# A change to a kernel

A Trainium2 kernel in Tile. Each change is traced through the code before it is run; then its result is given, and at the end why.

## The inputs

From the reference program:

~~~python
D_MODEL = 1024
BATCH = 1
SEQ = 256
DEPTH = 2
A_HEADS = 4
A_KEY_DIM = 128
A_VAL_DIM = 128
A_KEY_WIDTH = A_HEADS * A_KEY_DIM
A_WIDTH = A_HEADS * A_VAL_DIM
HGRN_CHUNK = 64
B_WIDTH = D_MODEL - A_WIDTH
B_BLOCKS = 8
B_BLOCK_DIM = B_WIDTH // B_BLOCKS
B_CONV = 4
RG_C = 8.0
C_HEADS = 16
C_HEAD_DIM = D_MODEL // C_HEADS
Q_BLOCK = 128
D_FF = 2816
FFN_CONV = 3
EPS = 1e-6
N_EVEN = (DEPTH + 1) // 2
N_ODD = DEPTH // 2
EVEN_SIZES = (A_KEY_WIDTH, A_KEY_WIDTH, A_WIDTH, A_WIDTH, B_WIDTH, B_WIDTH)
EVEN_IN = sum(EVEN_SIZES)
ODD_SIZES = (D_MODEL, D_MODEL, D_MODEL, C_HEADS)
ODD_IN = sum(ODD_SIZES)
N_MIXERS = 2
N_EVEN_2 = (DEPTH + 1) // 2
N_ODD_2 = DEPTH // 2
MLA_HEADS = 16
QK_NOPE = 64
QK_ROPE = 32
V_DIM = 64
Q_LORA = 384
KV_LORA = 256
MLA_IN = Q_LORA + KV_LORA + QK_ROPE
ROPE_THETA = 10000.0
NEG_INF = -1e30
S5_GROUP = 16
S5_GROUPS = D_MODEL // S5_GROUP
S5_STATE = 64
DT_MIN = 0.001
DT_MAX = 0.1
N_EXPERTS = 8
TOP_K = 2
D_FF_EXPERT = 3584
def setup_inputs(seed=0):
    out = dict(first_inputs(seed))
    for name, value in second_inputs(seed + 1).items():
        if name != "x":
            out[name + "_2"] = value
    return out
def setup_inputs(seed=0):
    import zlib
    import numpy as np
    out = dict(_drawn_inputs(seed))
    spreads = {}
    factors = {'hgrn_lb_logits': 4.924,
     'rg_ba': 8.0,
     'rg_bx': 8.0,
     'ffn_conv_b': 3.364,
     'mix_norm_2': 2.893,
     'mla_q_norm_2': 8.0,
     'mla_kv_norm_2': 5.224,
     's5_lambda_re_2': 64.0,
     's5_lambda_im_2': 26.824,
     's5_log_dt_2': 39.2,
     's5_b_re_2': 59.384,
     's5_b_im_2': 50.248,
     's5_c_re_2': 29.936,
     's5_c_im_2': 51.24,
     'ffn_norm_2': 3.825}
    for name, (base, spread) in spreads.items():
        noise = np.random.default_rng([zlib.crc32(name.encode()), seed]).standard_normal(out[name].shape)
        drawn = base * np.exp(spread * noise) if base else spread * noise
        out[name] = __import__('jax').numpy.asarray(drawn.astype(out[name].dtype))
    for name, factor in factors.items():
        out[name] = (out[name] * factor).astype(out[name].dtype)
    return out
~~~

## The kernel

This version passes the check below. Parts that the changes do not touch are left out, as marked.

~~~python
import math
from contextlib import ExitStack
import numpy as np
import concourse.bass as bass
import concourse.bacc as _bacc
import concourse.tile as tile
from concourse import mybir
from concourse.bass_utils import run_bass_kernel_spmd
F32 = mybir.dt.float32
F32R = mybir.dt.float32r
BF16 = mybir.dt.bfloat16
I32 = mybir.dt.int32
# ... lines 13 to 17 left out
P = 128
T = 256
D = 1024
KC = D // P
# ... lines 22 to 41 left out
class _Pack:
    def __init__(self):
        self.parts, self.at, self.n = [], {}, 0
# ... lines 45 to 47 left out
        self.at[name] = (self.n, a.shape[1])
# ... lines 49 to 52 left out
def _kpc(w, c):
    k, n = w.shape
    return np.ascontiguousarray(w.reshape(k // P, P, n // c, c).transpose(2, 1, 0, 3))
# ... lines 56 to 68 left out
def layout(I):
    o = {}
    o["xT"] = np.ascontiguousarray(I["x"][0].T.reshape(KC, P, T).transpose(1, 0, 2))
    pk = _Pack()
# ... lines 73 to 96 left out
    pk.add("lre", half(I["s5_lambda_re_2"][0]))
    pk.add("lim", half(I["s5_lambda_im_2"][0]))
    pk.add("ldt", half(np.broadcast_to(I["s5_log_dt_2"][0][:, None], (64, 64))))
    o["pk"] = pk.array()
# ... lines 101 to 114 left out
    o["w_ev"] = _kpc(np.concatenate(order, axis=1), 256)
# ... lines 116 to 122 left out
    o["w_ov"] = _kpc(w[:, 2048:3072], 256)
    o["w_of"] = _kpc(w[:, 3072:], 16)[0]
    o["w_oo"] = _rows(I["odd_w_out"][0], 2)
    w = I["mla_w_in_2"][0]
    o["w_mi"] = _kpc(w[:, :512], 256)
    o["w_mi2"] = _kpc(w[:, 512:], 160)[0]
    w = I["mla_w_uq_2"][0].reshape(384, 16, 96)
    w = np.concatenate(
        [w[:, :, 64:80].reshape(384, 256), w[:, :, 80:].reshape(384, 256), w[:, :, :64].reshape(384, 1024)], axis=1
    )
    o["w_uq"] = _kpc(w, 512)
    w = I["mla_w_ukv_2"][0].reshape(256, 16, 2, 64).transpose(0, 2, 1, 3).reshape(256, 2048)
    o["w_ukv"] = _kpc(w, 1024)
    o["w_mo"] = _rows(I["mla_w_o_2"][0], 2)
    o["w_su"] = _pairs(I["ffn_w_gate_2"][0], I["ffn_w_up_2"][0])
    o["w_sd"] = _rows(I["ffn_w_down_2"][0], 2)
    o["w_s5"] = _kpc(I["s5_w_in_2"][0], 256)
    w = I["s5_w_glu_2"][0]
    o["w_gl"] = _pairs(w[:, :D], w[:, D:])
    bc = np.stack(
# ... lines 143 to 150 left out
    bc = bc.reshape(4, 8, 4, P, 16).transpose(1, 3, 0, 2, 4)
    o["s5bc"] = np.ascontiguousarray(bc.reshape(8, P, 4, 64))
    o["w_rt"] = np.ascontiguousarray(I["moe_w_router_2"][0].reshape(KC, P, 8).transpose(1, 0, 2))
    gu = np.empty((8, 7, 2, 2, P, 4, 512), np.float32)
    for t, n in enumerate(("moe_w_gate_2", "moe_w_up_2")):
        gu[:, :, t] = I[n][0].reshape(8, 2, 4, P, 7, 512).transpose(0, 4, 1, 3, 2, 5)
    o["w_me"] = gu
# ... lines 158 to 163 stand in the diff
        self.pk_at, self.cst_at = pk_at, cst_at
        nc = self.nc
# ... lines 166 to 173 stand in the diff
        self.ps_g = pool("ps_g", 2, space=PSUM)
        self.ps_m = pool("ps_m", 2, space=PSUM)
        self.x = self.big.tile([P, KC, T], F32, tag="x", name="x")
        nc.sync.dma_start(self.x, i["xT"])
        self.pkt = self.cp.tile(list(i["pk"].shape), F32, name="pkt")
        nc.sync.dma_start(self.pkt, i["pk"])
        self.cstt = self.cp.tile(list(i["cst"].shape), F32, name="cstt")
        nc.sync.dma_start(self.cstt, i["cst"])
        self.ident = self.c("ident")
        self.ones = self.cp.tile([P, P], F32, name="ones")
        nc.vector.memset(self.ones, 1.0)
        self.n = 0
        self.identb = self.cp.tile([P, P], BF16, name="identb")
        nc.vector.tensor_copy(self.identb, self.ident)
        self.amask = self.cp.tile([P, P], BF16, name="amask")
        nc.vector.tensor_copy(self.amask, self.c("amask"))
# ... lines 190 to 198 left out
    def tl(self, pool, tag, shape, dt=F32, bufs=None):
        return pool.tile(shape, dt, tag=tag, name=self.nm(tag), bufs=bufs)
    def dump(self, name, ap):
        if name in self.dbg:
            self.nc.sync.dma_start(self.dbg[name], ap)
    def mm(self, out, lhsT, rhs, start, stop):
        self.nc.tensor.matmul(out, lhsT, rhs, start=start, stop=stop)
    def weights(self, view):
        nc = self.nc
# ... lines 208 to 230 stand in the diff
        self.mm(out, ah, bl, False, False)
        self.mm(out, al, bh, False, stop)
    def fm_tile(self, w, x, ms, kc=KC):
        ps = self.tl(self.ps_g, "g", [P, len(ms), T])
        for n, m in enumerate(ms):
            for k in range(kc):
                self.mm3(
                    ps[:, n, :],
                    (m(w[0], k), m(w[1], k)),
                    (x[0][:, k, :], x[1][:, k, :]),
                    k == 0,
                    k == kc - 1,
                )
        return ps
    def split(self, hi, lo, src):
        self.nc.scalar.activation(hi, src, AF.Copy)
        self.nc.vector.tensor_sub(lo, src, hi.bitcast(F32))
    def xpair(self, tag, n=KC):
        hi = self.tl(self.act, "xh", [P, n, T], F32R)
        lo = self.tl(self.act, "xl", [P, n, T], F32R)
        return hi, lo
    def rsqrt(self, src, width, shape):
        nc = self.nc
        v = self.tl(self.tmp, "rs_v", shape)
        nc.vector.tensor_scalar(v, src, 1.0 / width, EPS, op0=ALU.mult, op1=ALU.add)
        y = self.tl(self.tmp, "rs_y", shape)
        s = self.tl(self.tmp, "rs_s", shape, I32)
        nc.vector.tensor_scalar(s, v.bitcast(I32), 1, None, op0=ALU.logical_shift_right)
        nc.vector.tensor_scalar(y.bitcast(I32), s, -1.0, 1597463007.0, op0=ALU.mult, op1=ALU.add)
        t = self.tl(self.tmp, "rs_t", shape)
# ... lines 261 to 271 left out
    def rstd_rows(self, ps, width):
# ... lines 273 to 275 left out
        bc = self.tl(self.ps_m, "m", [P, T])
# ... lines 277 to 282 left out
    def prenorm(self, gain, sums=None):
        nc = self.nc
        if sums is None:
            sums = self.tl(self.ps_m, "m", [P, 2])
# ... lines 287 to 289 left out
        hi, lo = self.xpair("h")
# ... lines 291 to 295 left out
    def postnorm_add(self, acc, gain):
        with self.tc.tile_pool(name="pn", bufs=1) as pn:
            return self.postnorm_add_(pn, acc, gain)
    def postnorm_add_(self, pn, acc, gain):
        nc = self.nc
        sums = self.tl(self.ps_m, "m", [P, 2])
        mg = self.tl(pn, "mg", [P, KC, T])
        for c in range(KC):
            src = acc[c // 2][:, c % 2, :]
# ... lines 305 to 326 left out
    def even_block(self):
        with self.tc.tile_pool(name="ev", bufs=1) as ev:
            acc = self.even_mix(ev)
        return self.postnorm_add(acc, "ng01")
    def even_mix(self, ev, l=0):
        nc = self.nc
        i = self.i
        tmp = self.tmp
        S = [P, 4, T]
# ... lines 336 to 354 left out
        sp = self.tl(tmp, "sp", [P, 4])
# ... lines 356 to 359 left out
        nc.vector.tensor_tensor(sp, sp, z, op=ALU.add)
        nc.vector.tensor_scalar(sp, sp, 8.0, None, op0=ALU.mult)
# ... lines 362 to 372 left out
        for t in range(2):
            ps = fm(t)
            sg = self.tl(ev, "sg2", [P, 2, T], bufs=2)
# ... lines 376 to 406 left out
        for t in range(2):
            ps = fm(4 + t)
            sg = self.tl(ev, "sg2", [P, 2, T], bufs=2)
# ... lines 410 to 435 left out
        th = self.tl(ev, "e4", S, bufs=11)
# ... lines 437 to 440 left out
        nc.vector.tensor_scalar(rc, th, 1.0, None, op0=ALU.add)
        nc.vector.reciprocal(rc, rc)
        nc.vector.tensor_tensor(th, th, rc, op=ALU.mult)
        nc.scalar.activation(th, th, AF.Sqrt, scale=2.0)
        nc.vector.tensor_tensor(ig, ig, xf, op=ALU.mult)
        nc.vector.tensor_tensor(ig, ig, th, op=ALU.mult)
# ... lines 447 to 489 left out
        st = self.tl(ev, "hst", [P, 3, 4, P])
# ... lines 491 to 508 left out
        on = self.tl(ev, "e4", [P, 2, 4, P], bufs=11)
# ... lines 510 to 533 left out
        acc = self.acc_banks()
# ... lines 535 to 550 left out
    def ffn(self, h, w_up, w_down, act, side=()):
        i = self.i
        side = list(side)
        with self.tc.tile_pool(name="ff", bufs=2) as ff:
            acc = self.acc_banks()
            held = {}
            def downs(t):
                w = self.weights(i[w_down][t])
                for kk in range(2):
                    j = 2 * t + kk
                    a = held.pop(j)
                    for m in range(KC):
                        self.mm3(
                            acc[m // 2][:, m % 2, :],
                            tuple(x[:, kk, m * P : (m + 1) * P] for x in w),
                            a,
                            j == 0 and m % 2 == 0,
                            j == NFF - 1 and m % 2 == 1,
                        )
            for j in range(NFF):
                w = self.weights(i[w_up][j])
                ps = self.fm_tile(w, h, [lambda t, k, m=m: t[:, k, m, :] for m in range(2)])
                ge = act(ff, j, ps)
                ah = self.tl(ff, "ah", [P, T], F32R, bufs=4)
                al = self.tl(ff, "al", [P, T], F32R, bufs=4)
                self.split(ah, al, ge)
                held[j] = (ah, al)
                if side and j % 2 == 0:
                    side.pop(0)()
                if j >= 3 and j % 2 == 1:
                    downs((j - 3) // 2)
            downs(NFF // 2 - 1)
        return acc
    def conv_ffn(self, l, sums, side=()):
        nc = self.nc
        def act(ff, j, ps):
            hc = self.tl(ff, "hc", [P, 2, T])
            for m in range(2):
                c = j + NFF * m
                nc.scalar.activation(
                    hc[:, m, :], ps[:, m, :], AF.Identity, bias=self.g("fcb%d" % l, c), scale=self.g("fcw%d2" % l, c)
                )
                for s in (1, 2):
                    nc.vector.scalar_tensor_tensor(
                        hc[:, m, s:],
                        ps[:, m, : T - s],
                        self.g("fcw%d%d" % (l, 2 - s), c),
                        hc[:, m, s:],
                        op0=ALU.mult,
                        op1=ALU.add,
                    )
            ge = self.tl(ff, "ge", [P, T])
            nc.scalar.activation(ge, hc[:, 0, :], AF.Gelu_apprx_tanh)
            nc.vector.tensor_tensor(ge, ge, hc[:, 1, :], op=ALU.mult)
            return ge
# ... lines 606 to 612 stand in the diff
            nc.scalar.activation(ge, ps[:, 0, :], AF.Silu)
# ... lines 614 to 620 stand in the diff
        s2 = self.tl(self.ps_m, "m", [P, 2])
        for c in range(KC):
            nc.vector.tensor_tensor(self.x[:, c, :], self.x[:, c, :], acc[c // 2][:, c % 2, :], op=ALU.add)
            self.sq_sum(s2, self.x[:, c, :], c == 0, c == KC - 1)
        return s2
    def attend(self, ap, qa, ka, vt, kd, hd, po):
        nc = self.nc
        sc = self.tl(self.ps_m, "m", [P, 384])
        q, k = qa[:kd, hd, :], ka[:kd, hd, :]
        self.mm(sc[:, 0:128], q[:, 0:128], k[:, 0:128], True, False)
        self.mm(sc[:, 0:128], self.identb, self.amask, False, True)
        self.mm(sc[:, 128:384], q[:, 128:256], k, True, False)
        self.mm(sc[:, 256:384], self.identb, self.amask, False, True)
        mx = self.tl(ap, "mx", [P, 2])
        nc.vector.reduce_max(mx[:, 0:1], sc[:, 0:128], axis=AX.X)
        nc.vector.reduce_max(mx[:, 1:2], sc[:, 128:384], axis=AX.X)
# ... lines 637 to 645 left out
        pt = self.tl(self.ps_m, "m", [P, 384])
        for b, t in ((0, 0), (1, 1), (2, 1)):
            self.mm(pt[:, b * P : (b + 1) * P], p[:, b * P : (b + 1) * P], dg[:, t, :], True, True)
        pts = self.tl(ap, "pts", [P, 384])
        nc.scalar.activation(pts, pt, AF.Copy)
        r = slice(64 * (hd % 2), 64 * (hd % 2) + 64)
        self.mm(po[r, :], vt[:, 0, hd * 64 : hd * 64 + 64], pts[:, 0:256], True, False)
        self.mm(po[r, 128:256], vt[:, 1, hd * 64 : hd * 64 + 64], pts[:, 256:384], False, True)
# ... lines 654 to 662 left out
    def fox(self, sums):
# ... lines 664 to 666 left out
        with self.tc.tile_pool(name="fx", bufs=2) as ap:
# ... lines 668 to 676 left out
            S = [16, T]
# ... lines 678 to 710 left out
            acc = self.acc_banks()
# ... lines 712 to 725 left out
    def rint_sub(self, out, v, t):
        nc = self.nc
        M = 12582912.0
        nc.vector.tensor_scalar(t, v, M, M, op0=ALU.add, op1=ALU.subtract)
        nc.vector.tensor_tensor(out, v, t, op=ALU.subtract)
    def turns(self, out, ang, shape, hi_terms=4, lo_terms=3):
        nc = self.nc
        mk = lambda n, dt=F32: self.tl(self.tmp, "tn" + n, shape, dt, bufs=1)
        hi, lo, v, t, f = mk("h"), mk("l"), mk("v"), mk("t"), mk("f")
        nc.vector.tensor_scalar(hi.bitcast(I32), ang.bitcast(I32), -4096, None, op0=ALU.bitwise_and)
        nc.vector.tensor_tensor(lo, ang, hi, op=ALU.subtract)
        cs = INV2PI_PARTS
        nc.vector.memset(out, 0.0)
        for src, k in [(hi, c) for c in cs[:hi_terms]] + [(lo, c) for c in cs[:lo_terms]]:
# ... lines 740 to 743 left out
    def sin_cos(self, sn, cs, trn, shape):
        nc = self.nc
        v = self.tl(self.tmp, "tnv", shape, bufs=1)
        t = self.tl(self.tmp, "tnt", shape, bufs=1)
        nc.scalar.activation(sn, trn, AF.Sin, scale=TWO_PI)
        nc.vector.tensor_scalar(v, trn, 0.25, None, op0=ALU.add)
        self.rint_sub(v, v, t)
        nc.scalar.activation(cs, v, AF.Sin, scale=TWO_PI)
    def rope_tables(self):
        nc = self.nc
        tmp = self.tmp
# ... lines 755 to 778 left out
    def rotate(self, ap, n, rows, a, b, oa, ob, scale):
        nc = self.nc
        S = [rows, n, T]
        sn, cs = (t[:rows].rearrange("p (o t) -> p o t", o=1).to_broadcast(S) for t in self.rope)
        t1 = self.tl(ap, "rt1", S, bufs=1)
        t2 = self.tl(ap, "rt2", S, bufs=1)
        nc.vector.scalar_tensor_tensor(t1, a, scale, cs, op0=ALU.mult, op1=ALU.mult)
        nc.vector.scalar_tensor_tensor(t2, b, scale, sn, op0=ALU.mult, op1=ALU.mult)
        nc.vector.tensor_tensor(oa, t1, t2, op=ALU.subtract)
        nc.vector.scalar_tensor_tensor(t1, b, scale, cs, op0=ALU.mult, op1=ALU.mult)
        nc.vector.scalar_tensor_tensor(t2, a, scale, sn, op0=ALU.mult, op1=ALU.mult)
        nc.vector.tensor_tensor(ob, t1, t2, op=ALU.add)
    def mla(self, sums):
# ... lines 792 to 795 left out
        with self.tc.tile_pool(name="ml", bufs=2) as ap:
# ... lines 797 to 803 left out
            def lat(ps, m):
                if m < 3:
                    self.sq_sum(sq, ps, m == 0, m == 2)
                    nc.scalar.activation(cg[:, m, :], ps, AF.Copy, scale=self.g("qn", m))
                else:
                    self.sq_sum(skv, ps, m == 3, m == 4)
                    nc.scalar.activation(cg[:, m, :], ps, AF.Copy, scale=self.g("kvn", m - 3))
            for t in range(2):
                w = self.weights(i["w_mi"][t])
                ps = self.fm_tile(w, h, [lambda t, k, m=m: t[:, k, m * P : (m + 1) * P] for m in range(2)])
                for m in range(2):
                    lat(ps[:, m, :], 2 * t + m)
            w = self.weights(i["w_mi2"])
            ps = self.fm_tile(w, h, [lambda t, k: t[:, k, 0:P]])
            lat(ps[:, 0, :], 4)
            kp = self.tl(self.ps_g, "g", [32, T])
            for k in range(KC):
                self.mm3(kp, tuple(a[:, k, P:160] for a in w), tuple(a[:, k, :] for a in h), k == 0, k == KC - 1)
            kps = self.tl(ap, "kps", [32, T], bufs=1)
            nc.vector.tensor_copy(kps, kp)
            kd1 = self.tc.dram_tile([32, T], F32, name="kpe1")
# ... lines 825 to 829 left out
            kd2 = self.tc.dram_tile([16, 2, T], F32, name="kpe2")
            nc.sync.dma_start(kd2, kro)
            for b in range(2):
                nc.sync.dma_start(
                    ka[64 + 16 * b : 80 + 16 * b],
                    kd2[:, b, :].rearrange("r (o t) -> r o t", o=1).to_broadcast([16, 16, T]),
                )
            for sums_, m0, n, wid in ((sq, 0, 3, 384), (skv, 3, 2, 256)):
                rb = self.rstd_rows(sums_, wid)
                S = [P, n, T]
                hh = cg[:, m0 : m0 + n, :]
                nc.vector.tensor_tensor(hh, hh, rb.rearrange("p (o t) -> p o t", o=1).to_broadcast(S), op=ALU.mult)
                self.split(c[0][:, m0 : m0 + n, :], c[1][:, m0 : m0 + n, :], hh)
            w = self.weights(i["w_uq"][0])
            ms = lambda r: [lambda t, k, m=m: t[:, k, m * P : (m + 1) * P] for m in r]
            pa = self.fm_tile(w, c, ms((0, 1)), 3)
            pb = self.fm_tile(w, c, ms((2, 3)), 3)
            ab = self.tl(ap, "cg", [P, 2, 2, T], bufs=2)
            nc.scalar.activation(ab[:, 0], pa, AF.Copy)
            nc.scalar.activation(ab[:, 1], pb, AF.Copy)
            ro = self.tl(ap, "cg", [P, 2, 2, T], bufs=2)
            for a in range(2):
                x = slice(a, a + 1)
                self.rotate(ap, 1, P, ab[:, 0, x], ab[:, 1, x], ro[:, 0, x], ro[:, 1, x], scale)
            qd = self.tc.dram_tile([P, 2, 2, T], F32, name="qpe")
            nc.sync.dma_start(qd, ro)
            for b in range(2):
                for a in range(2):
                    nc.sync.dma_start(
                        qa[64 + 16 * b : 80 + 16 * b, 8 * a : 8 * a + 8, :],
                        qd[:, b, a, :].rearrange("(h r) t -> r h t", r=16),
                    )
            ckv = tuple(t[:, 3:5, :] for t in c)
            w = self.weights(i["w_ukv"][1])
            for n in range(2):
                for tt in range(2):
                    ps = self.tl(self.ps_g, "g", [P, 512])
                    for k in range(2):
                        self.mm3(
                            ps,
                            tuple(a[:, k, tt * P : (tt + 1) * P] for a in ckv),
                            tuple(a[:, k, n * 512 : (n + 1) * 512] for a in w),
                            k == 0,
                            k == 1,
                        )
                    nc.vector.tensor_copy(vt[:, tt, n * 512 : (n + 1) * 512], ps)
            o = self.xpair("att")
            acc = self.acc_banks()
            wk = self.weights(i["w_ukv"][0])
            for t in range(4):
                if t % 2 == 0:
                    wq = self.weights(i["w_uq"][1 + t // 2])
                pq = self.fm_tile(wq, c, ms((2 * t % 4, 2 * t % 4 + 1)), 3)
                pk = self.fm_tile(wk, ckv, ms((2 * t, 2 * t + 1)), 2)
                for m in range(2):
                    for b in range(2):
                        hd = 4 * t + 2 * m + b
                        nc.scalar.activation(qa[0:64, hd, :], pq[64 * b : 64 * b + 64, m, :], AF.Copy, scale=scale)
                        nc.vector.tensor_copy(ka[0:64, hd, :], pk[64 * b : 64 * b + 64, m, :])
            for j in range(KC):
                self.attend_pair(ap, qa, ka, vt, 96, j, o)
                if j % 2 == 1:
                    self.out_proj(acc, "w_mo", o, j // 2)
        return self.plain_add(acc)
    def acc_exp(self, out, v, shape):
        nc = self.nc
        mk = lambda n, dt=F32: self.tl(self.tmp, "ex" + n, shape, dt, bufs=1)
        n, r, t, p = mk("n"), mk("r"), mk("t"), mk("p", I32)
# ... lines 898 to 900 left out
        nc.vector.tensor_scalar(n, n, M, None, op0=ALU.subtract)
# ... lines 902 to 909 left out
    def cmul(self, outr, outi, ar, ai, br, bi, shape, pool, conj=False):
        nc = self.nc
        t1 = self.tl(pool, "cm1", shape)
        t2 = self.tl(pool, "cm2", shape)
        nc.vector.tensor_tensor(t1, ar, br, op=ALU.mult)
        nc.vector.tensor_tensor(t2, ai, bi, op=ALU.mult)
        nc.vector.tensor_tensor(outr, t1, t2, op=ALU.add if conj else ALU.subtract)
        t3 = self.tl(pool, "cm1", shape)
        t4 = self.tl(pool, "cm2", shape)
        nc.vector.tensor_tensor(t3, ai, br, op=ALU.mult)
        nc.vector.tensor_tensor(t4, ar, bi, op=ALU.mult)
        nc.vector.tensor_tensor(outi, t3, t4, op=ALU.subtract if conj else ALU.add)
    def s5_coeffs(self):
        nc = self.nc
        S = [P, 32]
        mk = lambda n: self.tl(self.tmp, "s5" + n, S, bufs=1)
# ... lines 926 to 931 stand in the diff
        nc.vector.tensor_tensor(v, lr, dt, op=ALU.mult)
        self.acc_exp(mag, v, S)
        nc.vector.tensor_tensor(v, li, dt, op=ALU.mult)
        self.turns(th, v, S)
        self.sin_cos(sc[:, 0, :], sc[:, 1, :], th, S)
        a = self.apow
        nc.vector.tensor_tensor(a[:, 0, 0, :], mag, sc[:, 1, :], op=ALU.mult)
        nc.vector.tensor_tensor(a[:, 0, 1, :], mag, sc[:, 0, :], op=ALU.mult)
        for k in range(3):
            x = (a[:, k, 0, :], a[:, k, 1, :])
            self.cmul(a[:, k + 1, 0, :], a[:, k + 1, 1, :], *x, *x, S, self.tmp)
        den, am = mk("den"), mk("am")
        nc.vector.tensor_tensor(den, lr, lr, op=ALU.mult)
        nc.vector.tensor_tensor(v, li, li, op=ALU.mult)
        nc.vector.tensor_tensor(den, den, v, op=ALU.add)
        nc.vector.reciprocal(den, den)
        nc.vector.tensor_scalar(am, a[:, 0, 0, :], 1.0, None, op0=ALU.subtract)
# ... lines 949 to 962 stand in the diff
        bc = self.tl(pool, "bc", [P, 4, 4, 16])
        nc.gpsimd.dma_start(bc.rearrange("p a j h -> p a (j h)"), self.i["s5bc"][c])
        def co(t, n, parts=slice(0, P)):
            rows = parts.stop - parts.start
            return t[parts, j].rearrange("p (j o) -> p j o", o=1).to_broadcast([rows, 4, n])
# ... lines 968 to 970 left out
        self.cmul(
            gr[:, :, 7, :], gi[:, :, 7, :], co(self.gam[:, 0, :], 16), co(self.gam[:, 1, :], 16), bc[:, 0], bc[:, 1], [P, 4, 16], pool
# ... lines 973 to 975 left out
        for ri, t in ((0, gr), (1, gi)):
            for b in range(2):
                r = slice(64 * b, 64 * b + 64)
                nc.gpsimd.tensor_copy(bd[r, ri, :, b, :], t[r, :, 7, :])
        for k, (dst, src) in enumerate(((slice(6, 7), slice(7, 8)), (slice(4, 6), slice(6, 8)), (slice(0, 4), slice(4, 8)))):
            n = 16 << k
            self.cmul(
# ... lines 983 to 986 left out
                fl(gr[:, :, src, :]),
                fl(gi[:, :, src, :]),
# ... lines 989 to 993 left out
        nc.gpsimd.tensor_copy(hr[:, :, 0, :], bc[:, 2])
        nc.gpsimd.tensor_scalar(hn[:, :, 0, :], bc[:, 3], -1.0, None, op0=ALU.mult)
        for k, dst, src in ((0, slice(1, 2), slice(0, 1)), (1, slice(2, 4), slice(0, 2)), (2, slice(4, 8), slice(0, 4)), (3, slice(8, 9), slice(0, 1))):
            n = 16 * (dst.stop - dst.start)
            self.cmul(
                fl(hr[:, :, dst, :]),
                fl(hn[:, :, dst, :]),
                fl(hr[:, :, src, :]),
                fl(hn[:, :, src, :]),
# ... lines 1003 to 1008 left out
        ps = self.tl(self.ps_m, "m", [P, P])
        for jj in range(4):
            r = slice(32 * jj, 32 * jj + 32)
            self.mm(ps[r, :], bd[:, 0, jj].rearrange("p a b -> p (a b)"), hr[:, jj, 0:8, :].rearrange("p a b -> p (a b)"), True, False)
            self.mm(ps[r, :], bd[:, 1, jj].rearrange("p a b -> p (a b)"), hn[:, jj, 0:8, :].rearrange("p a b -> p (a b)"), False, True)
        nc.scalar.activation(self.kk[:, c, :], ps, AF.Copy)
        ets = self.tl(pool, "ets", [P, 4, 2, P])
        for q in range(2):
            ps = self.tl(self.ps_m, "m", [P, 2, 2, P])
            for jj in range(2):
                for ri, t in ((0, gr), (1, gi)):
                    nc.tensor.transpose(ps[:, jj, ri, :], t[:, 2 * q + jj].rearrange("p a b -> p (a b)"), self.ident)
            nc.scalar.activation(ets[:, 2 * q : 2 * q + 2], ps, AF.Copy)
        nc.gpsimd.dma_start(self.et[c], ets)
        nc.gpsimd.dma_start(self.fd[c][:, 0], hr[:, :, 1:9, :].rearrange("p j k h -> p j (k h)"))
        nc.gpsimd.dma_start(self.fd[c][:, 1], hn[:, :, 1:9, :].rearrange("p j k h -> p j (k h)"))
    def s5(self, sums):
        nc = self.nc
        i = self.i
# ... lines 1028 to 1046 stand in the diff
                        U[16 * s : 16 * s + 16],
# ... lines 1048 to 1073 stand in the diff
                    W,
                    self.kk[:, c, :].rearrange("p (k x o) -> p k x o", k=8, x=1).to_broadcast([P, 8, 8, 16]),
                    self.c("gmask").rearrange("p (x g o) -> p x g o", x=1, g=8).to_broadcast([P, 8, 8, 16]),
                    op=ALU.mult,
                )
                W = W.rearrange("p k g o -> p k (g o)")
                nc.vector.scalar_tensor_tensor(
                    W[:, 0, :], self.ident, self.g("s5d", c), W[:, 0, :], op0=ALU.mult, op1=ALU.add
                )
                uc = u[:, c].rearrange("p s n -> p (s n)")
                if c % 2 == 0:
# ... lines 1085 to 1135 stand in the diff
                ps = self.fm_tile(w, (yh, yl), [lambda t, k, m=m: t[:, k, m, :] for m in range(2)])
                sg = self.tl(sp, "sg", [P, T])
                nc.scalar.activation(sg, ps[:, 1, :], AF.Sigmoid)
                nc.vector.tensor_tensor(sg, sg, ps[:, 0, :], op=ALU.mult)
                nc.vector.tensor_tensor(self.x[:, j, :], self.x[:, j, :], sg, op=ALU.add)
                self.sq_sum(s2, self.x[:, j, :], j == 0, j == KC - 1)
        return s2
    def route(self, mp, sums):
        nc = self.nc
        rb = self.rstd_rows(sums, D)
        h = self.tl(mp, "y", [P, KC, T], bufs=1)
        wr = self.tl(mp, "wr", [P, KC, 8], bufs=1)
        nc.sync.dma_start(wr, self.i["w_rt"])
        for c in range(KC):
            nc.vector.scalar_tensor_tensor(h[:, c, :], self.x[:, c, :], self.g("ffnn1", c), rb, op0=ALU.mult, op1=ALU.mult)
        lg = self.tl(mp, "lg", [P, 2, 8], bufs=1)
        ps = self.tl(self.ps_g, "g", [P, 2, 8])
        for t in range(2):
            for c in range(KC):
                self.mm(ps[:, t, :], h[:, c, t * P : (t + 1) * P], wr[:, c, :], c == 0, c == KC - 1)
# ... lines 1156 to 1159 left out
        for t in range(2):
            for q in range(2):
                for src in (h, self.x):
                    ps = self.tl(self.ps_g, "g", [P, 4, P])
                    for c in range(4):
                        nc.tensor.transpose(ps[:, c, :], src[:, 4 * q + c, t * P : (t + 1) * P], self.ident)
                    fl = ps.rearrange("p a b -> p (a b)")
                    sl = slice(512 * q, 512 * q + 512)
                    if src is h:
# ... lines 1169 to 1171 left out
        S = [P, 2, 8]
        mk = lambda n, s=S: self.tl(mp, "rt" + n, s, bufs=1)
        eq, oh1, oh2, lg2 = mk("eq"), mk("o1"), mk("o2"), mk("l2")
        m, ix = mk("m", [P, 2, 2]), mk("ix", [P, 2, 1])
# ... lines 1176 to 1197 left out
        ps = self.tl(self.ps_g, "g", [P, 3, 8])
# ... lines 1199 to 1219 left out
        for part, src in enumerate((hh, hl)):
# ... lines 1221 to 1232 left out
        ps = self.tl(self.ps_m, "m", [P, 3, P])
# ... lines 1234 to 1242 left out
    def expert_ffn(self, mp, e, xg, hooks):
        nc = self.nc
        i = self.i
        py = [self.tl(self.ps_g, "g", [P, 512]) for _ in range(2)]
# ... lines 1247 to 1261 left out
        for c in range(7):
# ... lines 1263 to 1286 left out
            th = self.tl(mp, "th", [P, 4, P], F32R)
# ... lines 1288 to 1310 left out
    def experts(self, mp, base, r):
# ... lines 1312 to 1314 left out
        for e in range(8):
# ... lines 1316 to 1319 left out
            if e < 7:
                hooks[4] = lambda e=e: nxt.append(self.expert_gather(mp, e + 1, base, r))
            py = self.expert_ffn(mp, e, g[0], hooks)
            pend = (self.expert_gate(mp, py, g[2]), g[1])
# ... lines 1324 to 1326 left out
    def moe(self, sums, out):
        nc = self.nc
        with self.tc.tile_pool(name="moe", bufs=2) as mp:
            r = self.route(mp, sums)
# ... lines 1331 to 1336 left out
            nc.sync.dma_start(fg, self.i["fng"].to_broadcast([P, D]))
# ... lines 1338 to 1343 left out
                nc.vector.scalar_tensor_tensor(xo[:, t, :], xo[:, t, :], rr[:, t : t + 1], fg, op0=ALU.mult, op1=ALU.mult)
            nc.sync.dma_start(out.rearrange("(t p) d -> p t d", p=P), xo)
def dense(n, tc, upto):
    s = n.even_block()
# ... lines 1348 to 1355 stand in the diff
    s = n.fox(s)
# ... lines 1357 to 1363 stand in the diff
    s = n.mla(s)
# ... lines 1365 to 1375 stand in the diff
    with ExitStack() as ctx:
        n = Net(ctx, tc, i, out, pk_at, cst_at, dbg or {})
        with tc.tile_pool(name="act", bufs=2) as n.act:
            s = dense(n, tc, upto)
        if upto >= 7:
            n.moe(s, out)
def kernel(**I):
    I = {k: np.asarray(v) for k, v in I.items()}
    arrays, pk_at, cst_at = layout(I)
    nc = _bacc.Bacc("TRN2", target_bir_lowering=False, num_devices=1)
    ins = {
        k: nc.dram_tensor(k, list(v.shape), mybir.dt.from_np(v.dtype), kind="ExternalInput").ap() for k, v in arrays.items()
# ... lines 1388 to 1395 left out
~~~

## The check

Each version is built for the chip and then run in the instruction-level simulator with its race detector on. The run must end, and the outputs must be finite and agree with the reference within bounds. A version can fail by a data race, a semaphore race, a deadlock, NaN or inf, wrong values, a read of memory that it has not written, or a refusal by the build. The simulator fills memory that was never written with NaN and refuses most reads of bytes that still belong to an earlier tile. Tile gives a tile its slot at its first write; tiles of one tag take their slots in the order in which the code first writes them, while other ready work may be reordered; a deadlock over slots is found when the kernel is built.

## Change 1, to the kernel above

~~~diff
--- before.py
+++ after.py
@@ -130,9 +130,11 @@
     w = np.concatenate(
         [w[:, :, 64:80].reshape(384, 256), w[:, :, 80:].reshape(384, 256), w[:, :, :64].reshape(384, 1024)], axis=1
     )
-    o["w_uq"] = _kpc(w, 512)
+    o["w_uqr"] = _kpc(w[:, :512], 512)[0]
+    o["w_uqn"] = _kpc(w[:, 512:], 256)
     w = I["mla_w_ukv_2"][0].reshape(256, 16, 2, 64).transpose(0, 2, 1, 3).reshape(256, 2048)
-    o["w_ukv"] = _kpc(w, 1024)
+    o["w_uk"] = _kpc(w[:, :1024], 256)
+    o["w_uv"] = _kpc(w[:, 1024:], 512)
     o["w_mo"] = _rows(I["mla_w_o_2"][0], 2)
     o["w_su"] = _pairs(I["ffn_w_gate_2"][0], I["ffn_w_up_2"][0])
     o["w_sd"] = _rows(I["ffn_w_down_2"][0], 2)
@@ -158,6 +160,12 @@
     o["w_md"] = np.ascontiguousarray(I["moe_w_down_2"][0].reshape(8, 14, 2, P, D).transpose(0, 1, 3, 2, 4))
     o["fng"] = I["final_norm_2"].reshape(1, D)
     return o, pk.at, cst.at
+class _Pieces:
+    def __init__(self, tiles, per):
+        self.tiles, self.per = tiles, per
+    def __getitem__(self, ix):
+        p, k, *rest = ix
+        return self.tiles[k // self.per][(p, k % self.per, *rest)]
 class Net:
     def __init__(self, ctx, tc, i, out, pk_at, cst_at, dbg):
         self.tc, self.nc, self.i, self.out, self.dbg = tc, tc.nc, i, out, dbg
@@ -166,8 +174,8 @@
         pool = lambda name, bufs, **k: ctx.enter_context(tc.tile_pool(name=name, bufs=bufs, **k))
         self.cp = pool("cp", 1)
         self.raw = pool("raw", 3)
-        self.whi = pool("whi", 3)
-        self.wlo = pool("wlo", 3)
+        self.whi = pool("whi", 4)
+        self.wlo = pool("wlo", 4)
         self.big = pool("big", 1)
         self.tmp = pool("tmp", 2)
         self.ps_acc = pool("ps_acc", 4, space=PSUM)
@@ -208,23 +216,27 @@
         shape = list(view.shape)
         n = int(np.prod(shape[1:]))
         raw = self.tl(self.raw, "raw", [P, n])
-        hi = self.tl(self.whi, "hi", [P, n], F32R)
-        lo = self.tl(self.wlo, "lo", [P, n], F32R)
         flat = view
         if len(shape) == 3:
             flat = view.rearrange("p a b -> p (a b)")
         elif len(shape) == 4:
             flat = view.rearrange("p a b c -> p (a b c)")
         nc.sync.dma_start(raw, flat)
-        nc.scalar.activation(hi, raw, AF.Copy)
-        nc.vector.tensor_sub(lo, raw, hi.bitcast(F32))
-        if len(shape) == 3:
-            f = lambda t: t.rearrange("p (a b) -> p a b", a=shape[1])
-        elif len(shape) == 4:
-            f = lambda t: t.rearrange("p (a b c) -> p a b c", a=shape[1], b=shape[2])
-        else:
-            f = lambda t: t
-        return f(hi), f(lo)
+        pieces = min(d for d in range(1, shape[1] + 1) if shape[1] % d == 0 and n // d <= 1024)
+        his, los = [], []
+        m, per = n // pieces, shape[1] // pieces
+        for q in range(pieces):
+            src = raw[:, q * m : (q + 1) * m]
+            hi = self.tl(self.whi, "hi", [P, m], F32R)
+            lo = self.tl(self.wlo, "lo", [P, m], F32R)
+            self.split(hi, lo, src)
+            for out, t in ((his, hi), (los, lo)):
+                if len(shape) == 4:
+                    t = t.rearrange("p (a b c) -> p a b c", a=per, b=shape[2])
+                else:
+                    t = t.rearrange("p (a b) -> p a b", a=per)
+                out.append(t)
+        return _Pieces(his, per), _Pieces(los, per)
     def mm3(self, out, a, b, start, stop):
         (ah, al), (bh, bl) = a, b
         self.mm(out, ah, bh, start, False)
@@ -606,7 +618,7 @@
         h = self.prenorm("ng%d2" % l, sums)
         acc = self.ffn(h, "w_fu%d" % l, "w_fd%d" % l, act, side)
         return self.postnorm_add(acc, "ng%d3" % l)
-    def swiglu(self, sums):
+    def swiglu(self, sums, side=()):
         nc = self.nc
         def act(ff, j, ps):
             ge = self.tl(ff, "ge", [P, T])
@@ -614,7 +626,7 @@
             nc.vector.tensor_tensor(ge, ge, ps[:, 1, :], op=ALU.mult)
             return ge
         h = self.prenorm("ffnn0", sums)
-        acc = self.ffn(h, "w_su", "w_sd", act)
+        acc = self.ffn(h, "w_su", "w_sd", act, side)
         return self.plain_add(acc)
     def plain_add(self, acc):
         nc = self.nc
@@ -840,7 +852,7 @@
                 hh = cg[:, m0 : m0 + n, :]
                 nc.vector.tensor_tensor(hh, hh, rb.rearrange("p (o t) -> p o t", o=1).to_broadcast(S), op=ALU.mult)
                 self.split(c[0][:, m0 : m0 + n, :], c[1][:, m0 : m0 + n, :], hh)
-            w = self.weights(i["w_uq"][0])
+            w = self.weights(i["w_uqr"])
             ms = lambda r: [lambda t, k, m=m: t[:, k, m * P : (m + 1) * P] for m in r]
             pa = self.fm_tile(w, c, ms((0, 1)), 3)
             pb = self.fm_tile(w, c, ms((2, 3)), 3)
@@ -860,27 +872,26 @@
                         qd[:, b, a, :].rearrange("(h r) t -> r h t", r=16),
                     )
             ckv = tuple(t[:, 3:5, :] for t in c)
-            w = self.weights(i["w_ukv"][1])
             for n in range(2):
+                w = self.weights(i["w_uv"][n])
                 for tt in range(2):
                     ps = self.tl(self.ps_g, "g", [P, 512])
                     for k in range(2):
                         self.mm3(
                             ps,
                             tuple(a[:, k, tt * P : (tt + 1) * P] for a in ckv),
-                            tuple(a[:, k, n * 512 : (n + 1) * 512] for a in w),
+                            tuple(a[:, k, :] for a in w),
                             k == 0,
                             k == 1,
                         )
                     nc.vector.tensor_copy(vt[:, tt, n * 512 : (n + 1) * 512], ps)
             o = self.xpair("att")
             acc = self.acc_banks()
-            wk = self.weights(i["w_ukv"][0])
             for t in range(4):
-                if t % 2 == 0:
-                    wq = self.weights(i["w_uq"][1 + t // 2])
-                pq = self.fm_tile(wq, c, ms((2 * t % 4, 2 * t % 4 + 1)), 3)
-                pk = self.fm_tile(wk, ckv, ms((2 * t, 2 * t + 1)), 2)
+                wq = self.weights(i["w_uqn"][t])
+                wk = self.weights(i["w_uk"][t])
+                pq = self.fm_tile(wq, c, ms((0, 1)), 3)
+                pk = self.fm_tile(wk, ckv, ms((0, 1)), 2)
                 for m in range(2):
                     for b in range(2):
                         hd = 4 * t + 2 * m + b
@@ -926,6 +937,8 @@
         self.apow = self.cp.tile([P, 4, 2, 32], F32, name="apow")
         self.gam = self.cp.tile([P, 2, 32], F32, name="gam")
         self.kk = self.cp.tile([P, 8, P], F32, name="kk")
+        self.mag = self.cp.tile([P, 32], F32, name="mag")
+        self.turn = self.cp.tile([P, 32], F32, name="turn")
         lr, li = self.g("lre"), self.g("lim")
         dt, v, th, sc, mag = mk("dt"), mk("v"), mk("th"), self.tl(self.tmp, "s5sc", [P, 2, 32], bufs=1), mk("mag")
         self.acc_exp(dt, self.g("ldt"), S)
@@ -949,14 +962,49 @@
         self.cmul(self.gam[:, 0, :], self.gam[:, 1, :], am, a[:, 0, 1, :], lr, li, S, self.tmp, conj=True)
         for k in range(2):
             nc.vector.tensor_tensor(self.gam[:, k, :], self.gam[:, k, :], den, op=ALU.mult)
-        self.na8 = self.cp.tile([P, 2, 32], F32, name="na8")
-        nc.vector.tensor_scalar(self.na8[:, 0, :], a[:, 3, 1, :], -1.0, None, op0=ALU.mult)
-        nc.vector.tensor_copy(self.na8[:, 1, :], a[:, 3, 1, :])
-        self.ar8 = self.cp.tile([P, 2, 32], F32, name="ar8")
-        for k in range(2):
-            nc.vector.tensor_copy(self.ar8[:, k, :], a[:, 3, 0, :])
+        nc.vector.tensor_copy(self.mag, mag)
+        nc.vector.tensor_copy(self.turn, th)
         self.et = self.tc.dram_tile([8, P, 4, 2, P], F32, name="s5et")
         self.fd = self.tc.dram_tile([8, P, 2, 4, P], F32, name="s5fd")
+    def s5_tables(self, pool, work):
+        nc = self.nc
+        S = [P, 32]
+        mk = lambda n: self.tl(self.tmp, "s5" + n, S, bufs=1)
+        self.cosn = self.tl(pool, "cosn", [P, 32, 32], bufs=1)
+        self.sinn = self.tl(pool, "sinn", [P, 2, 32, 32], bufs=1)
+        self.rho = self.tl(pool, "rho", [P, 32, 32], bufs=1)
+        v, t = mk("v"), mk("th")
+        for k in range(3):
+            m = self.mag if k == 0 else v
+            nc.vector.tensor_tensor(v, m, m, op=ALU.mult)
+        nc.vector.tensor_copy(self.rho, v.rearrange("p (j o) -> p j o", o=1).to_broadcast([P, 32, 32]))
+        nc.vector.memset(self.rho[:, :, 0:1], 0.0)
+        nc.vector.tensor_scalar(v, self.turn, 8.0, None, op0=ALU.mult)
+        self.rint_sub(v, v, t)
+        C, Sn = self.cosn, self.sinn[:, 0]
+        nc.vector.memset(C[:, :, 0:1], 1.0)
+        nc.vector.memset(Sn[:, :, 0:1], 0.0)
+        ph = self.tl(self.tmp, "s5ph", [P, 2, 32], bufs=2)
+        self.sin_cos(ph[:, 1, :], ph[:, 0, :], v, S)
+        bc = lambda a, m: a.rearrange("p (j o) -> p j o", o=1).to_broadcast([P, 32, m])
+        for k in range(5):
+            m = 1 << k
+            self.cmul(
+                C[:, :, m : 2 * m],
+                Sn[:, :, m : 2 * m],
+                bc(ph[:, 0, :], m),
+                bc(ph[:, 1, :], m),
+                C[:, :, 0:m],
+                Sn[:, :, 0:m],
+                [P, 32, m],
+                work,
+            )
+            if k < 4:
+                p2 = self.tl(self.tmp, "s5ph", [P, 2, 32], bufs=2)
+                x = (ph[:, 0, :], ph[:, 1, :])
+                self.cmul(p2[:, 0, :], p2[:, 1, :], *x, *x, S, self.tmp)
+                ph = p2
+        nc.vector.tensor_scalar(self.sinn[:, 1], Sn, -1.0, None, op0=ALU.mult)
     def s5_unit(self, pool, c):
         nc = self.nc
         j = slice(4 * c, 4 * c + 4)
@@ -1028,19 +1076,16 @@
         h = self.prenorm("mixn1", sums)
         with self.tc.tile_pool(name="s5", bufs=2) as sp:
             u = self.tl(sp, "u", [P, KC, 8, 32], bufs=1)
-            e = self.tl(sp, "e", [P, 2, 32, 32], bufs=1)
-            X = self.tl(sp, "X", [P, 2, 32, 32], bufs=1)
             ud = self.tc.dram_tile([KC, P, 8, 32], F32, name="s5u")
-            yd = self.tc.dram_tile([2, P, 32, 32], F32, name="s5y")
+            yd = self.tc.dram_tile([4, P, 16, 32], F32, name="s5y")
             yh, yl = self.xpair("y")
             pcs = []
-            def project(f):
-                for t in (2 * f, 2 * f + 1):
-                    w = self.weights(i["w_s5"][t])
-                    ps = self.fm_tile(w, h, [lambda t, k, m=m: t[:, k, m * P : (m + 1) * P] for m in range(2)])
-                    nc.scalar.activation(u[:, 2 * t : 2 * t + 2], ps.rearrange("p m (n s) -> p m s n", s=8), AF.Copy)
-                U = self.tl(sp, "U", [P, 32, 32], bufs=1)
-                cs = slice(4 * f, 4 * f + 4)
+            def project(t):
+                w = self.weights(i["w_s5"][t])
+                ps = self.fm_tile(w, h, [lambda t, k, m=m: t[:, k, m * P : (m + 1) * P] for m in range(2)])
+                cs = slice(2 * t, 2 * t + 2)
+                nc.scalar.activation(u[:, cs], ps.rearrange("p m (n s) -> p m s n", s=8), AF.Copy)
+                U = self.tl(sp, "U", [P, 16, 32])
                 nc.sync.dma_start(ud[cs].rearrange("c p s n -> p c s n"), u[:, cs])
                 for s in range(8):
                     nc.sync.dma_start(
@@ -1048,26 +1093,43 @@
                         ud[cs, :, s, :].rearrange("c (g h) n -> h (c g) n", h=16),
                     )
                 return U
-            def drive(f, U):
-                for c in range(4 * f, 4 * f + 4):
+            def recur(t, U):
+                pe = self.tl(self.ps_m, "m", [P, 2, 8, 32])
+                for m in range(2):
                     et = self.tl(sp, "et", [P, 4, 2, P])
-                    nc.sync.dma_start(et, self.et[c])
-                    pe = self.tl(self.ps_m, "m", [P, 2, 4, 32])
+                    nc.sync.dma_start(et, self.et[2 * t + m])
                     for g in range(8):
                         r = slice(64 * (g % 2), 64 * (g % 2) + 64)
                         for ri in range(2):
-                            self.mm(pe[r, ri, g // 2, :], et[:, g // 2, ri, r], U[:, 8 * (c - 4 * f) + g, :], True, True)
-                    nc.vector.tensor_copy(e[:, :, 4 * c : 4 * c + 4, :], pe)
-            def recur(f):
-                js = slice(16 * f, 16 * f + 16)
-                nc.vector.memset(X[:, :, js, 0], 0.0)
-                for n in range(31):
-                    t1 = self.tl(sp, "xt1", [P, 2, 16])
-                    t2 = self.tl(sp, "xt2", [P, 2, 16])
-                    nc.vector.tensor_tensor(t1, self.ar8[:, :, js], X[:, :, js, n], op=ALU.mult)
-                    nc.vector.tensor_tensor(t2, self.na8[:, :, js], X[:, ::-1, js, n], op=ALU.mult)
-                    nc.vector.tensor_tensor(t1, t1, e[:, :, js, n], op=ALU.add)
-                    nc.vector.tensor_tensor(X[:, :, js, n + 1], t1, t2, op=ALU.add)
+                            self.mm(pe[r, ri, 4 * m + g // 2, :], et[:, g // 2, ri, r], U[:, 8 * m + g, :], True, True)
+                js = slice(8 * t, 8 * t + 8)
+                S = [P, 2, 8, 32]
+                S1 = [P, 2, 8, 31]
+                cs = self.cosn[:, js].rearrange("p (o j) n -> p o j n", o=1).to_broadcast(S)
+                sn = self.sinn[:, :, js]
+                t1 = self.tl(sp, "xt1", S)
+                t2 = self.tl(sp, "xt2", S, bufs=1)
+                z = self.tl(sp, "xz", S, bufs=1)
+                nc.vector.tensor_tensor(t1[:, :, :, 1:], pe[:, :, :, 0:31], cs[:, :, :, 1:], op=ALU.mult)
+                nc.vector.tensor_tensor(t2[:, :, :, 1:], pe[:, ::-1, :, 0:31], sn[:, :, :, 1:], op=ALU.mult)
+                nc.vector.memset(t1[:, :, :, 0:1], 0.0)
+                nc.vector.tensor_tensor(t1[:, :, :, 1:], t1[:, :, :, 1:], t2[:, :, :, 1:], op=ALU.add)
+                for ri in range(2):
+                    nc.vector.tensor_tensor_scan(
+                        z[:, ri].rearrange("p j n -> p (j n)"),
+                        self.rho[:, js].rearrange("p j n -> p (j n)"),
+                        t1[:, ri].rearrange("p j n -> p (j n)"),
+                        0.0,
+                        op0=ALU.mult,
+                        op1=ALU.add,
+                    )
+                t3 = self.tl(sp, "xt1", S)
+                t4 = self.tl(sp, "xt2", S, bufs=1)
+                X = self.tl(sp, "X", S)
+                nc.vector.tensor_tensor(t3, z, cs, op=ALU.mult)
+                nc.vector.tensor_tensor(t4, z[:, ::-1], sn, op=ALU.mult)
+                nc.vector.tensor_tensor(X, t3, t4, op=ALU.subtract)
+                return X
             def inner(c):
                 W = self.tl(sp, "W", [P, 8, 8, 16])
                 nc.vector.tensor_tensor(
@@ -1085,51 +1147,55 @@
                     pcs.append(self.tl(self.ps_acc, "acc", [P, 2, T]))
                 for k in range(8):
                     self.mm(pcs[-1][:, c % 2, 32 * k :], W[:, k], uc[:, : T - 32 * k], k == 0, k == 7)
-            def outer(f):
-                ys = self.tl(sp, "ys", [P, 32, 32], bufs=1)
-                yv = ys.rearrange("p (c j b) n -> p c j b n", c=4, b=2)
-                for c in range(4):
+            def outer(t, X):
+                ys = self.tl(sp, "ys", [P, 16, 32])
+                yv = ys.rearrange("p (c j b) n -> p c j b n", c=2, b=2)
+                for c in range(2):
                     fw = self.tl(sp, "fw", [P, 2, 4, P])
-                    nc.sync.dma_start(fw, self.fd[4 * f + c])
+                    nc.sync.dma_start(fw, self.fd[2 * t + c])
                     py = [self.tl(self.ps_m, "m", [P, 4, 32]) for _ in range(2)]
                     for jj in range(4):
                         for ri in range(2):
                             for b in range(2):
                                 r = slice(64 * b, 64 * b + 64)
-                                self.mm(
-                                    py[b][:, jj, :], fw[r, ri, jj, :], X[r, ri, 16 * f + 4 * c + jj, :], ri == 0, ri == 1
-                                )
+                                self.mm(py[b][:, jj, :], fw[r, ri, jj, :], X[r, ri, 4 * c + jj, :], ri == 0, ri == 1)
                     for b in range(2):
                         nc.scalar.activation(yv[:, c, :, b, :], py[b], AF.Copy)
-                nc.sync.dma_start(yd[f], ys)
-                yi = self.tl(sp, "yi", [P, 4, 8, 32], bufs=1)
-                src = yd[f].rearrange("(t o) (c g) n -> g o c t n", o=16, g=8)
+                nc.sync.dma_start(yd[t], ys)
+                yi = self.tl(sp, "yi", [P, 2, 8, 32])
+                src = yd[t].rearrange("(t o) (c g) n -> g o c t n", o=16, g=8)
                 for g in range(8):
                     nc.sync.dma_start(yi[16 * g : 16 * g + 16], src[g])
                 return yi
             def finish(f, yi):
-                for c in range(4 * f, 4 * f + 4):
-                    yc = yi[:, c - 4 * f].rearrange("p t n -> p (t n)")
+                for c in range(2 * f, 2 * f + 2):
+                    yc = yi[:, c - 2 * f].rearrange("p t n -> p (t n)")
                     nc.vector.tensor_tensor(yc, yc, pcs[c // 2][:, c % 2, :], op=ALU.add)
-                    yg = self.tl(sp, "yg", [P, T])
+                    yg = self.tl(sp, "sg", [P, T])
                     nc.scalar.activation(
                         yg.rearrange("p (n s) -> p n s", s=8), yc.rearrange("p (s n) -> p n s", s=8), AF.Gelu_apprx_tanh
                     )
                     self.split(yh[:, c, :], yl[:, c, :], yg)
-            U0 = project(0)
-            U1 = project(1)
-            drive(0, U0)
-            recur(0)
-            drive(1, U1)
-            for c in range(4):
+            Us, Xs, ys = {}, {}, {}
+            for t in range(4):
+                Us[t] = project(t)
+                if t >= 2:
+                    Xs[t - 2] = recur(t - 2, Us[t - 2])
+                if t >= 3:
+                    ys[t - 3] = outer(t - 3, Xs[t - 3])
+            for c in range(KC):
                 inner(c)
-            recur(1)
-            y0 = outer(0)
-            for c in range(4, 8):
-                inner(c)
-            finish(0, y0)
-            y1 = outer(1)
-            finish(1, y1)
+                if c == 1:
+                    Xs[2] = recur(2, Us[2])
+                    ys[1] = outer(1, Xs[1])
+                    finish(0, ys[0])
+                if c == 4:
+                    Xs[3] = recur(3, Us[3])
+                    ys[2] = outer(2, Xs[2])
+                    finish(1, ys[1])
+            ys[3] = outer(3, Xs[3])
+            finish(2, ys[2])
+            finish(3, ys[3])
             s2 = self.tl(self.ps_acc, "acc", [P, 2])
             for j in range(KC):
                 w = self.weights(i["w_gl"][j])
@@ -1348,8 +1414,7 @@
     n.dump("xa0", n.x)
     if upto < 1:
         return
-    with tc.tile_pool(name="s5p", bufs=1) as sp:
-        s = n.conv_ffn(0, s, [n.rope_tables, n.s5_coeffs] + [lambda c=c: n.s5_unit(sp, c) for c in range(8)])
+    s = n.conv_ffn(0, s)
     n.dump("xb0", n.x)
     if upto < 2:
         return
@@ -1357,7 +1422,7 @@
     n.dump("xa1", n.x)
     if upto < 3:
         return
-    s = n.conv_ffn(1, s)
+    s = n.conv_ffn(1, s, [n.rope_tables, n.s5_coeffs])
     n.dump("xb1", n.x)
     if upto < 4:
         return
@@ -1365,11 +1430,13 @@
     n.dump("xc0", n.x)
     if upto < 5:
         return
-    s = n.swiglu(s)
-    n.dump("xd0", n.x)
-    if upto < 6:
-        return
-    s = n.s5(s)
+    with tc.tile_pool(name="s5t", bufs=2) as st:
+        with tc.tile_pool(name="s5p", bufs=1) as sp:
+            s = n.swiglu(s, [lambda c=c: n.s5_unit(sp, c) for c in range(8)] + [lambda: n.s5_tables(st, sp)])
+        n.dump("xd0", n.x)
+        if upto < 6:
+            return
+        s = n.s5(s)
     n.dump("xc1", n.x)
     return s
 def build(tc, i, out, pk_at, cst_at, dbg=None, upto=99):
~~~

### Trace

1. Hunks in diff order.
 - `layout`: `w_uq` becomes `w_uqr` [128,3,512] and `w_uqn` [4,128,3,256]. `w_ukv` becomes `w_uk` [4,128,2,256] and `w_uv` [2,128,2,512].
 - `_Pieces`: an indexer that maps (p, k, rest) to tile k//per.
 - Pools `whi`, `wlo`: 3 to 4 bufs. `weights` cuts hi/lo into pieces of at most 1024 columns.
 - `swiglu`: gains `side`.
 - `mla`: weights taken per t and per n.
 - `s5_coeffs`: drops `na8`, `ar8`; adds `mag`, `turn` in `cp`.
 - `s5_tables`: new `cosn`, `sinn`, `rho`; tag `s5ph`; `cm1`/`cm2` in `work`.
 - `s5`: quarters instead of halves, with `recur` as a scan; tags U, xt1, xt2, xz, X, ys, yi, sg.
 - `dense`: the side work moves; pools `s5t` and `s5p` go round `swiglu`.

2. `weights`. For [128,8,256], n = 2048 and d = 2 gives 1024, so m = 1024, per = 4. For `w_mi2` [128,8,160], n = 1280, two pieces of 640. For `w_uqr`, n = 1536; d = 1 fails, d = 2 does not divide 3, d = 3 gives 512, per = 1. `w_uqn` (768), `w_uk` (512) and `w_uv` (1024) are one piece. For the 4-D pairs [128,8,2,128], per = 4 and b = 2, so c = 128. Flat columns `q*m` start at row q*per of axis 1, so k = 5 lands in tile 1, row 1: correct. Printed users index `t[:, k, m, :]`, `x[:, kk, ...]`, `a[:, k, P:160]` with integer k; a slice for k would fail in `k // self.per`. Uses in the left-out lines (even mix, fox, experts) are not visible.

3. Can four piece slots starve? `ffn` holds an up weight (2 pieces) only across one `fm_tile`, then a down weight (2 pieces) across `downs`. `w_uqr` takes 3 slots, freed after `pb`. In the t loop wq and wk take one each. No printed user holds more than 4 pieces, and no release needs a later piece. Left-out holders cannot be counted.

4. `mla` columns. Previously chunk `1 + t // 2` with blocks `2 * t % 4`: for t = 3 that is columns 512 + 512 + 256 = 1280. Now `w_uqn[3]` is 512 + 768 = 1280. For keys, block 2t of 128 equals chunk t of 256. For values, `n * 512` is chunk n. All agree.

5. Moved side work. `conv_ffn(1, s, [n.rope_tables, n.s5_coeffs])` precedes `mla` and `swiglu`, so the rope, `kk`, `et`, `fd`, `gam` and `apow` tiles exist before use. `swiglu` has 9 entries; `if side and j % 2 == 0` pops one per even j. NFF is 2816/128 = 22, giving 11 pops: all 9 run, `s5_tables` last at j = 16.

6. `self.mag` and `self.turn` are copies of `mag` and `th`. Does anything overwrite `th` between? `sin_cos` only reads `trn`; the printed `cmul` calls and `mk("am")` use other tags. Closed on the printed lines.

7. `s5_tables`. Loop k = 0, 1, 2 yields mag^2, mag^4, mag^8, and `rho` column 0 is set to 0. The angle is 8*turn less its nearest integer; `sin_cos(ph[:, 1, :], ph[:, 0, :], v, S)` places cos in row 0. Inside, `tnv` and `tnt` are other tags than `s5v`. Doubling: k = 0 writes column 1 from column 0; k = 2 writes 4..7 with ph = e^{4i theta}; k = 4 writes 16..31. Columns 0 come from memsets, so all 32 are written before `sinn[:, 1]` negates them. Outputs m..2m never overlap inputs 0..m. `s5ph` has 2 slots; p2 at k = 1 reuses the slot of the first ph, last read at k = 0. `cm1` with one buffer: t3 is first written after `outr` has read t1. That closes within `cmul`.

8. Accuracy of the phase: an f32 turn error near 3e-8, times 8 and times 31, times 2 pi, is about 5e-5 rad. No gross shift comes from it; the check's bound is not shown.

9. The recurrence. The old rule is X[n+1] = A X[n] + e[n], with `na8` = (-ai, +ai). Put z[n] = e^{-i theta n} X[n]; then z[n] = rho z[n-1] + e^{-i theta n} e[n-1]. Code: `t1[..., 1:]` = pe[0:31]*cos[1:], `t2` = swapped pe times (sin, -sin). Real: er cos + ei sin. Imaginary: ei cos - er sin. Both right. Unrotation: `t3 - t4` gives zr cos - zi sin and zi cos + zr sin. Right as well.

10. Scan boundaries. Flattened length is 256 = 8 rows of 32. At positions 0, 32, ... 224, rho = 0 and t1 = 0 by `nc.vector.memset(t1[:, :, :, 0:1], 0.0)`, so z restarts at 0, as X[0] = 0 did. t2 column 0 is unwritten; is it read? The add reads `t2[:, :, :, 1:]` only. t4 writes all of its tile. No NaN source remains.

11. Operand legality. `pe` is [128,2,8,32] fp32 = 2048 bytes, exactly one bank. Each `tensor_tensor` on it has one PSUM input; the PSUM page of the Trainium skill allows at most one for VectorE. The pattern with `::-1` has three free dims, as has the gmask product in `inner`. The scan operands are flat SBUF rows, all starting at partition 0, so the quadrant hazard does not arise. `pe` matmuls are each start and stop; the PSUM page says `first_mm` clears bits, not data, and nothing accumulates across them.

12. U slots. `U` has 2 slots, and at t = 2 `project(2)` writes U2 before the code reaches `recur(0)`, the reader of U0. A cycle? U2's DMA waits for U0's release; that needs `recur(0)`'s matmuls, which need `pe`, `et` and U0, none of which depends on U2. Other ready work may be reordered, so `recur(0)` can go ahead. The same holds for U3 against `recur(1)`, whose `pe` needs only the first `pe` read out. No cycle.

13. Other slots. X: X0 and X1 live, `outer(0)` frees X0 before `recur(2)`. yi: ys[0] and ys[1] live, `finish(0)` at c = 1 frees one; it needs `pcs[0]`, complete after inner(0) and inner(1). At c = 4, yi2 takes that slot and `finish(1)` uses `pcs[1]`, complete after inner(3). `outer(3)` then uses yi1's slot. `finish(2)` and `finish(3)` follow inner(7). `xt2` with one buffer: t2 is read by the add before t4. The fifth `acc` tile `s2` waits for `pcs[0]`, freed by `finish(0)`.

14. Indices in `outer`: ys has 16 columns = (c 2, j 4, b 2), so the group within a chunk is 2j + b. `src[g]` is [16,2,8,32], matching `yi[16 * g : 16 * g + 16]`. `X[r, ri, 4 * c + jj, :]` has index at most 7 of 8. In `recur`, `4 * m + g // 2` also reaches 7, and `U[:, 8 * m + g]` reaches 15.

15. Space. The hi/lo pools go from 2*3*8 = 48 KiB to 2*4*4 = 32 KiB if every tile there comes from `weights`. The `s5` pool goes from about 64 to 58 KiB, and `s5t` adds 4 + 8 + 4 = 16. Net about -6 KiB. In `swiglu`, against the old `conv_ffn(0)`: +16 for `s5t`, about +2 for `cm1`/`cm2`, -16 weights, -4 for `hc`. It does not grow. A left-out use of `whi` at 8 KiB would change this and is not visible.

16. Weighing. No fault follows from the printed lines. The riskiest new accesses are the U slot reuse ahead of its reader, closed because `recur(t - 2, Us[t - 2])` needs nothing of U2, and the scan across row ends, closed by `nc.vector.memset(self.rho[:, :, 0:1], 0.0)`. The remaining doubt lies in unseen callers of `weights`. The forecast is that the version passes.

Verdict before the run: it passes the check (chance of passing: 85 in 100).

### Result

The version passed the check.

## Why change 1 passed

A near version deadlocked:

~~~text
DeadlockException: Deadlock detected!
Tile hi_1300_8777 (needed by I-8779, InstActivation from kernel.py::256) is waiting for a slot of tag 'hi' of pool 'whi' (bufs=4); all of that tag's slots are held by hi_1291_8759, hi_1293_8763, hi_1296_8769, hi_1298_8773.
Tile g_1305_8840 (needed by I-8841, InstMatmult from kernel.py::211) is waiting for a slot of tag 'g' of pool 'ps_g' (bufs=2); all of that tag's slots are held by g_1302_8781, g_1304_8821.
Tile raw_1382_9225 (needed by I-9226, InstDMACopy from kernel.py::222) is waiting for a slot of tag 'raw' of pool 'raw' (bufs=3); all of that tag's slots are held by raw_1295_8767, raw_1306_8861, raw_1347_9061.
[cut]
~~~

From that version to this one (the hunks that bear on the fault; 3 others are left out):

~~~diff
--- before.py
+++ after.py
@@ -131,7 +131,9 @@
         [w[:, :, 64:80].reshape(384, 256), w[:, :, 80:].reshape(384, 256), w[:, :, :64].reshape(384, 1024)], axis=1
     )
-    o["w_uq"] = _kpc(w, 512)
+    o["w_uqr"] = _kpc(w[:, :512], 512)[0]
+    o["w_uqn"] = _kpc(w[:, 512:], 256)
     w = I["mla_w_ukv_2"][0].reshape(256, 16, 2, 64).transpose(0, 2, 1, 3).reshape(256, 2048)
-    o["w_ukv"] = _kpc(w, 1024)
+    o["w_uk"] = _kpc(w[:, :1024], 256)
+    o["w_uv"] = _kpc(w[:, 1024:], 512)
     o["w_mo"] = _rows(I["mla_w_o_2"][0], 2)
     o["w_su"] = _pairs(I["ffn_w_gate_2"][0], I["ffn_w_up_2"][0])
@@ -879,5 +881,5 @@
                             ps,
                             tuple(a[:, k, tt * P : (tt + 1) * P] for a in ckv),
-                            tuple(a[:, k, n * 512 : (n + 1) * 512] for a in w),
+                            tuple(a[:, k, :] for a in w),
                             k == 0,
                             k == 1,
~~~

The change cuts each hi/lo pair into pieces that take one of four slots each, so the risk was two weight tensors held together needing more than four. In the `mla` loop both `wq` and `wk` are live. The lines `wq = self.weights(i["w_uqn"][t])` and `wk = self.weights(i["w_uk"][t])` keep it right: [128,3,256] is 768 columns and [128,2,256] is 512, one piece each, two slots in all.

The near version's loop lines are not among the hunks shown, but its layout still has `w_uq` and `w_ukv`, which the kernel above reads there. With them `wk = self.weights(i["w_ukv"][0])` is 2048 columns, so two pieces, alive until the last trip. Its `wq = self.weights(i["w_uq"][1 + t // 2])` is 1536 columns; two does not divide three, so three pieces. Two plus three is five against `bufs=4`. The message fits: `hi_1300_8777` waits while `hi_1291_8759`, `hi_1293_8763` (two pieces made before `raw_1295_8767`, as `wk` is) and `hi_1296_8769`, `hi_1298_8773` (the first two of the three made after it, as `wq` is) hold every slot. The first `pq` needs the third piece and `wk` is read in later trips, so nothing is released. The waits on `ps_g` and `raw` likely follow from that.

The rule, from the message and the code: pieces live together must fit the tag's `bufs`.

On a chip. No chip run of this version is shown, and a pass in the simulator leaves that open.

The trace in hindsight. The forecast was right. Step 3 decided it: it counted one slot each for `wq` and `wk`, and three for `w_uqr`, which is finished with before the loop; step 2 supplies the counts (768, 512, and 1536 cut into three). No step that the verdict rests on is false. Step 12 is stricter than the code in one clause: `ps_m` has two slots, so the `pe` of `recur(1)` need not wait for the first `pe` to be read out. The column check in step 4, the 256-element scan in step 10 and the 58 KiB and 16 KiB sums in step 15 recount the same.

The pass settles, for the check, the doubts of steps 2 and 3 over unseen callers of `weights`, the reuse of `U` in step 12, the phase accuracy in step 8 and the space in step 15. Steps 3 and 15 rested partly on left-out lines. Step 6 rested on the printed lines only.

To carry over. When a change cuts a tensor into pieces that each take a slot of one tag, compute the piece count of every tensor from its shape, including dimensions that do not divide evenly, and add up those live together in a loop against `bufs`.
